# A change to a kernel

A Trainium2 kernel in raw Bass. Each change is traced through the code before it is run; then its result is given, and at the end why.

## The inputs

From the reference program:

~~~python
D_MODEL = 1024
BATCH = 1
SEQ = 512
DEPTH = 2
CHUNK = 64
Q_BLOCK = 128
HEAD_DIM = 64
D_MIX = D_MODEL
A_HEADS = 6
A_LEFT_CHUNKS = 8
A_REL_MAX = 128
A_NUM_REL = CHUNK + A_REL_MAX
B_HEADS = 5
IDX_HEADS = 8
IDX_DIM = 32
TOPK_MAX = 256
C_HEADS = 5
C_Q_RANK = 384
C_KV_RANK = 256
C_NOPE = 64
C_ROPE = 32
C_V = 64
D_FF = 2816
ROPE_THETA = 10000.0
EPS = 1e-6
NEG = -1e30
A_W = A_HEADS * HEAD_DIM
B_W = B_HEADS * HEAD_DIM
C_W = C_HEADS * C_V
IN_SIZES = (A_W, A_W, A_W, B_W, B_W, B_W, IDX_HEADS * IDX_DIM, IDX_DIM, IDX_HEADS,
            C_Q_RANK, C_KV_RANK, C_ROPE)
D_IN = 3 * A_W + 3 * B_W + IDX_HEADS * IDX_DIM + IDX_DIM + IDX_HEADS + C_Q_RANK + C_KV_RANK + C_ROPE
DEPTH_2 = 1
N_MEM = 256
FOX_HEADS = D_MODEL // HEAD_DIM
FOX_W = FOX_HEADS * HEAD_DIM
SB_HEADS = D_MODEL // HEAD_DIM
SB_W = SB_HEADS * HEAD_DIM
LRU_W = D_MODEL
LRU_BLOCKS = D_MODEL // HEAD_DIM
LRU_BW = LRU_W // LRU_BLOCKS
LRU_CONV = 4
LRU_C = 8.0
MEM_HEADS = 4
MEM_W = MEM_HEADS * MEM_HD
def setup_inputs(seed=0):
    out = dict(first_inputs(seed))
    for name, value in second_inputs(seed + 1).items():
        if name != "x":
            out[name + "_2"] = value
    return out
def setup_inputs(seed=0):
    import zlib
    import numpy as np
    out = dict(_drawn_inputs(seed))
    spreads = {}
    factors = {'ffn1_norm': 3.017,
     'mix_norm': 2.918,
     'a_rel_bias': 4.658,
     'c_q_norm': 8.0,
     'c_kv_norm': 8.0,
     'ffn2_norm': 3.848,
     'attn_norm_g_2': 6.161,
     'mem_norm_g_2': 8.0,
     'fox_q_norm_g_2': 8.0,
     'fox_k_norm_g_2': 8.0,
     'lru_conv_b_2': 4.781,
     'lru_b_a_2': 46.94,
     'lru_b_x_2': 40.879,
     'mem_q_norm_g_2': 8.0,
     'mem_k_norm_g_2': 8.0,
     'b_gate_2': 29.943,
     'ffn_norm_g_2': 14.202,
     'ffn_conv_b_2': 40.447}
    for name, (base, spread) in spreads.items():
        noise = np.random.default_rng([zlib.crc32(name.encode()), seed]).standard_normal(out[name].shape)
        drawn = base * np.exp(spread * noise) if base else spread * noise
        out[name] = __import__('jax').numpy.asarray(drawn.astype(out[name].dtype))
    for name, factor in factors.items():
        out[name] = (out[name] * factor).astype(out[name].dtype)
    return out
~~~

## The kernel

This version passes the check below. Parts that the changes do not touch are left out, as marked.

~~~python
from contextlib import ExitStack
import numpy as np
import concourse.bass as bass
from concourse import mybir
F32 = mybir.dt.float32
F32R = mybir.dt.float32r
ACT = mybir.ActivationFunctionType
ALU = mybir.AluOpType
P = 128
S = 512
D = 1024
KT = D // P
TT = S // P
LAYERS = 2
# ... lines 15 to 18 left out
NMEM = 256
# ... lines 20 to 29 left out
V_FFN1, V_MIX, V_CQ, V_CKV, V_FFN2, NVL = 0, 8, 16, 19, 21, 29
# ... lines 31 to 34 left out
U_GU, U_DN = 2 * FT, FT
# ... lines 36 to 40 left out
U_WO = U_UKV + 2
U_FFN2 = U_WO + KT
# ... lines 43 to 58 left out
U_UP2 = _u; _u += U_GU
# ... lines 60 to 62 left out
def build(nc, A, out, stage=99):
    ctx = ExitStack()
    def sem(name):
        return ctx.enter_context(nc.semaphore(name))
# ... lines 67 to 75 left out
    X = sb("x", [P, KT, S])
# ... lines 77 to 88 left out
    SG = sb("s_ring", [P, 2, S])
    GU = sb("gu_ring", [P, 2, S])
    T = sb("t_ring", [P, 2, 520])
    TMP = sb("tmp", [P, S])
    VL = sb("layer_vectors", [P, LAYERS, NVL])
    VC = sb("this_layers_vectors", [P, NVL])
    V2 = sb("block2_vectors", [P, NV2])
    RS = sb("root_mean_square", [P, 2, 8])
    RR = sb("its_reciprocal", [P, 2, 8])
# ... lines 98 to 104 left out
    B = [nc.alloc_psum_tensor(f"bank{i}", [P, S], F32) for i in range(8)]
    def c_block(i):
        return CON[:, i, :]
    raw_in = [sem(f"raw_in{i}") for i in range(RING)]
    w_hi = sem("w_hi")
# ... lines 110 to 116 stand in the diff
    nm_stat = sem("norm_summed")
    nm_rt = sem("norm_root")
    nm_rr = sem("norm_reciprocal")
# ... lines 120 to 126 stand in the diff
    gl_done = sem("gl_done")
    dn_done = sem("down_done")
    out_st = sem("out_stored")
    passed = sem("passed")
    def pass_wait(e):
        e.sem_inc(passed, 1)
# ... lines 133 to 136 left out
    def load(sp, q, c, dst, src):
        sp.wait_ge(w_lo, q * RING + (c + 1))
        pass_wait(sp)
        sp.dma_start(dst, src).then_inc(raw_in[slot(c)], 16)
    def load_cols(sp, q, c, w, c0, width=P):
        dst = raw_tile(c, KT, P)
        load(sp, q, c, dst if width == P else dst[:, :, 0:width],
             w[:, bass.ds(c0, width)].rearrange("(k p) c -> p k c", p=P))
    def hi(act, q, c):
# ... lines 146 to 149 left out
        act.activation(WH[:, slot(c), :], RAW[:, slot(c), :], ACT.Copy).then_inc(w_hi, 1)
    def lo(dve, q, c):
# ... lines 152 to 154 left out
        dve.tensor_tensor(WL[:, slot(c), :], RAW[:, slot(c), :], WH[:, slot(c), :].bitcast(F32),
                          ALU.subtract).then_inc(w_lo, 1)
    def products(pe, bank, c, cols, xh, xl, start=True, stop=True):
        return product3(pe, bank, WH[:, slot(c), cols], WL[:, slot(c), cols], xh, xl, start, stop)
    def product3(pe, bank, wh, wl, xh, xl, start, stop):
        pe.matmul(bank, wh, xh, start=start, stop=False)
        pe.matmul(bank, wl, xh, start=False, stop=False)
        return pe.matmul(bank, wh, xl, start=False, stop=stop)
    def split_ready(pe, q, c):
        pe.wait_ge(w_lo, q * RING + (c + 5))
    def norm_act(act, src, n, width, dim, t0, n0, ready, stat_bank, dst=None):
        act.drain()
        for k in range(n):
            ready(act, k)
            act.wait_ge(nm_stat, t0 + max(k + 1, 2))
            act.activation(SG[:, k % 2, 0:width], src(k), ACT.Square).then_inc(nm_sq, 1)
        act.wait_ge(nm_stat, t0 + (n + 2))
        act.activation(RS[:, 0, 0:width // P], stat_bank[:, 0:width // P], ACT.Sqrt,
                       bias=EPSC[:, 0:1], scale=1.0 / dim).then_inc(nm_rt, 1)
# ... lines 174 to 180 stand in the diff
            for t in range(width // P):
                last = pe.matmul(stat_bank[:, t:t + 1], SG[:, k % 2, t * P:(t + 1) * P], ONE[:, 0:1],
                                 start=(k == 0 and t == 0), stop=(k == n - 1), skip_group_check=True)
            last.then_inc(nm_stat, 1)
        pe.wait_ge(nm_rr, n0 + 1)
        for t in range(width // P):
# ... lines 187 to 208 stand in the diff
        return X[:, k, :]
    def ffn_sp(sp, q, c, wg, wu, wd):
# ... lines 211 to 215 left out
    def down_sp(sp, q, c, wd):
        def rows(qq, cc, k):
            load(sp, qq, cc, RAW[:, slot(cc), :], wd[bass.ds(k, P), :])
# ... lines 219 to 224 left out
    def down_split(split, e, q, c):
        split(e, q, c + AHEAD)
        with e.Fori(0, 4) as i:
            for t in range(4):
                split(e, q + i, c + 1 + t + AHEAD)
# ... lines 230 to 235 stand in the diff
                hi(act, q + i, c + 2 * t + AHEAD)
                act.wait_ge(w_used, (q + i) * RING + (c + 2 * t + 5))
                act.wait_ge(gu_done, j + 1)
                act.activation(SG[:, t, :], B[2 * t][:, :], ACT.Silu).then_inc(silu_done, 1)
                hi(act, q + i, c + 2 * t + 1 + AHEAD)
                act.wait_ge(gu_done, j + 3)
                act.activation(GH[:, i * 2 + t, :], GU[:, t, :], ACT.Copy).then_inc(gh_done, 1)
        down_split(hi, act, q + FT // 2, c)
    def ffn_dve(dve, q, c, f):
        with dve.Fori(0, FT // 2) as i:
            for t in range(2):
# ... lines 247 to 251 left out
                dve.wait_ge(gl_done, j + 1)
                dve.tensor_tensor(GU[:, t, :], SG[:, t, :], B[2 * t + 1][:, :], ALU.mult).then_inc(gu_done, 1)
        down_split(lo, dve, q + FT // 2, c)
    def x_update_dve(dve, f, scale, x0):
        for m in range(KT):
            dve.wait_ge(dn_done, f * KT + (m + 1))
            dve.scalar_tensor_tensor(x_tile(m), B[m][:, :], scale, x_tile(m), ALU.mult,
                                     ALU.add).then_inc(x_done, 1)
    def ffn_pool(pool, f):
        with pool.Fori(0, FT // 2) as i:
            for t in range(2):
                pool.wait_ge(gh_done, f * FT + i * 2 + (t + 1))
                pool.tensor_tensor(GL[:, i * 2 + t, :], GU[:, t, :], GH[:, i * 2 + t, :].bitcast(F32),
                                   ALU.subtract).then_inc(gl_done, 1)
    def ffn_pe(pe, q, c, f, h_ready):
        def tile(qq, cc, bank, ready=None):
            split_ready(pe, qq, cc)
            for k in range(KT):
                if ready:
                    ready(k)
# ... lines 272 to 284 stand in the diff
    def down_pe(pe, q, c, f):
        def rows(qq, cc, k, start=False, stop=False, order=range(KT)):
            split_ready(pe, qq, cc)
            for m in order:
                if start and m == 0:
                    pe.wait_ge(gu_done, f * FT + FT + 2)
                last = products(pe, B[m][:, :], cc, slice(m * P, (m + 1) * P), GH[:, k, :], GL[:, k, :],
# ... lines 292 to 294 left out
            if stop:
                pe.drain()
                pe.sem_inc(w_used, 1)
            else:
                last.then_inc(w_used, 1)
        pe.wait_ge(gl_done, f * FT + (FT - 1 + 2))
        rows(q, c, 0, start=True, order=[4, 5, 6, 7, 0, 1, 2, 3])
        pe.wait_ge(gl_done, f * FT + (FT + 2))
        pass_wait(pe)
# ... lines 304 to 319 left out
    CQH = g("c_q_hi", 42, [P, 3, S], F32R)
    CQL = g("c_q_lo", 48, [P, 3, S], F32R)
    CKH = g("c_kv_hi", 54, [P, 2, S], F32R)
    CKL = g("c_kv_lo", 58, [P, 2, S], F32R)
# ... lines 324 to 346 left out
    bm_ev = sem("bias_ready")
# ... lines 348 to 360 left out
    def item(unit, kind, dst, M=P, kt=KT, col=0, stride=P, scale=1.0, rows=None, cos=0, units=1):
# ... lines 362 to 396 left out
    def project_pe(pe, q, c, items, p0, r0, xh, xl, ready=None, width=S, hn0=0, post_ready=None):
        r = -1
        todo = {}
        for s in range(len(items) + 2):
            if s < len(items):
# ... lines 402 to 411 left out
                if unit_ends(items, s):
                    pe.drain()
                    pe.sem_inc(w_used, x["units"])
            if s - 2 >= 0 and s - 2 < len(items) and items[s - 2]["kind"] == "hnorm":
# ... lines 416 to 418 left out
                for t in range(width // P):
                    src = RR[:, rr % 2, t:t + 1].to_broadcast([P, P]) if nc_ == 1 else TMP[:, t * P:(t + 1) * P]
                    last = pe.transpose(B[4 + rr % 2][:, t * P:(t + 1) * P], src, c_block(C_ID))
                last.then_inc(post_mm, 1)
            if 1 <= s <= len(items) and items[s - 1]["kind"] not in ("copy", "skip"):
# ... lines 424 to 442 left out
                bank = B[4 + r % 2]
# ... lines 444 to 447 left out
                else:
                    src = T[0:M, r % 2, 0:S] if x["kind"] == "rope" else x["dst"][x["rows"]] \
# ... lines 450 to 453 left out
    def project_act(act, q, c, items, p0, r0, width=S, hn0=0, guard=None):
# ... lines 455 to 458 left out
        for s in range(len(items) + 1):
            if s < len(items):
# ... lines 461 to 463 left out
                M = x["M"]
                src = B[s % 4][0:M, 0:width]
                act.wait_ge(pj_mm, p0 + (s + 1))
                dst = x["dst"]
                if x["kind"] not in ("copy", "skip"):
                    r += 1
                if in_ring(x):
                    act.wait_ge(post_done, r0 + (r + 1))
                    dst = T[0:M, r % 2, 0:width]
                elif dst.shape[0] < M:
                    src = B[s % 4][x["rows"], 0:width]
# ... lines 475 to 494 left out
    def project_dve(dve, q, c, items, p0, r0, width=S, hn0=0):
        dve.drain()
        for s in range(len(items) + 2):
# ... lines 498 to 507 left out
            if 1 <= s <= len(items) and items[s - 1]["kind"] not in ("copy", "skip"):
# ... lines 509 to 522 left out
                bank = B[4 + r % 2]
                if x["kind"] == "v":
                    dve.tensor_copy(x["dst"], bank[:, 0:width // P * M].rearrange("p (t m) -> p t m", m=M)
                                    ).then_inc(post_done, 1)
# ... lines 527 to 529 left out
                src = T[0:M, r % 2, 0:S] if x["kind"] == "rope" else x["dst"][rows] \
                    if x["dst"].shape[0] == M else x["dst"]
                dst = x["dst"] if x["kind"] == "rope" else src
# ... lines 533 to 607 left out
    def step(i, width, qk, mask, v, out, group, kts=None):
# ... lines 609 to 611 left out
        for n, (h, low) in enumerate(heads):
# ... lines 613 to 642 left out
    def attend_pe(pe, steps, n0, y0, per_group=1, open_last=False, joined=False, hook=None):
# ... lines 644 to 680 left out
    def attend_act(act, steps, n0, y0, g0, y_of, per_group=1, open_last=False):
        act.drain()
        for n in range(len(steps) + 5):
            if n < len(steps):
                w = steps[n]["width"]
                act.wait_ge(smax_done, n0 + (n + 3))
# ... lines 687 to 689 left out
            if 2 <= n < len(steps) + 2:
                m = n - 2
                w = steps[m]["width"]
                act.wait_ge(tr_done, n0 + (m + 3))
                act.wait_ge(pv_done, n0 + (m + 1))
                act.activation(GU[:, m % 2, 0:w], B[2 + m % 2][:, 0:w], ACT.Copy).then_inc(pt_done, 1)
            group = take_heads(steps, n, open_last)
            if group is not None:
                act.wait_ge(o_done, g0 + (group + 1))
                for bank, dst_hi, dst_lo in y_of(group):
                    act.activation(dst_hi, B[bank][:, :], ACT.Copy).then_inc(y_hi, 1)
    def attend_dve(dve, steps, n0, y0, g0, y_of, per_group=1, open_last=False, hook=None):
        dve.drain()
        for n in range(len(steps) + 5):
            if n < len(steps):
# ... lines 705 to 708 left out
                dve.wait_ge(qk_done, n0 + (n + 1))
                dve.wait_ge(tr_done, n0 + (n + 1))
                pass_wait(dve)
# ... lines 712 to 714 left out
            if 1 <= n < len(steps) + 1:
                m = n - 1
                w = steps[m]["width"]
                dve.wait_ge(exp_done, n0 + (m + 1))
                dve.reciprocal(RSUM[:, m % 2:m % 2 + 1], SUM[:, m % 2:m % 2 + 1])
                dve.drain()
                dve.tensor_scalar(SG[:, m % 2, 0:w], SG[:, m % 2, 0:w], RSUM[:, m % 2:m % 2 + 1], None,
                                  ALU.mult).then_inc(nrm_done, 1)
            group = take_heads(steps, n, open_last)
            if group is not None:
                for a, (bank, dst_hi, dst_lo) in enumerate(y_of(group)):
                    dve.wait_ge(y_hi, y0 + (per_group * group + a + 1))
                    dve.tensor_tensor(dst_lo, B[bank][:, :], dst_hi.bitcast(F32), ALU.subtract).then_inc(y_lo, 1)
# ... lines 728 to 730 left out
    def bias_dma(pool, l, ext, r_ready):
        for h in range(6):
# ... lines 733 to 736 left out
            pass_wait(pool)
            pool.dma_start(T[:, h % 2, 0:S], bass.AP(ext.tensor, (l * 6 + h) * (5 * P), [[1, P], [1, S]])
                           ).then_inc(bm_in[h % 2], 16)
    def bias_pe(pe, l, h):
        pe.wait_ge(bm_in[h % 2], l * 48 + 16 * (h // 2 + 1))
        pe.wait_ge(bm_ev, l * 6 + (h + 1))
        pe.matmul(B[7][:, :], c_block(C_J), T[:, h % 2, 0:S], start=True, stop=True).then_inc(bm_mm, 1)
    def bias_dve(dve, l, h):
        dve.drain()
        dve.wait_ge(bm_mm, l * 6 + (h + 1))
        dve.tensor_tensor(BM[:, h % 2, :], B[7][:, :], MASK[:, :], ALU.add).then_inc(bm_ev, 1)
# ... lines 748 to 751 left out
    def out_pe(pe, q, c, x0, ready):
        for m in range(KT):
            split_ready(pe, q, c + m)
            if m >= 4:
                pe.wait_ge(x_done, x0 + (m - 3))
# ... lines 757 to 762 left out
    def out_dve(dve, q, c):
        dve.drain()
        for m in range(KT):
            lo(dve, q, c + m + AHEAD)
            dve.wait_ge(w_used, q * RING + (c + m + 5))
            dve.tensor_tensor(x_tile(m), B[m % 4][:, :], x_tile(m), ALU.add).then_inc(x_done, 1)
    QL = U_LAYER // RING
    N_T, N_N = 8 + 8 + 3 + 2 + 8, 5
# ... lines 771 to 773 left out
    def cq_tile(k):
        return CQR[:, k, :]
    def ckv_tile(k):
        return CKR0[:, :] if k == 0 else CKR1[:, :]
    cq_parts = (lambda k: CQH[:, k, :]), (lambda k: CQL[:, k, :])
    ckv_parts = (lambda k: CKH[:, k, :]), (lambda k: CKL[:, k, :])
    def wait_x(e, value):
        return lambda _, k: e.wait_ge(x_done, value + (k + 1))
# ... lines 782 to 788 left out
    def layer_act(act, l):
        q = l * QL
        norm_act(act, x_tile, KT, S, D, l * N_T, l * N_N, lambda e, k: e.wait_ge(x_done, l * XL + (k + 1)), B[0],
                 h_parts())
        ffn_act(act, q, 0, l * 2)
        norm_act(act, x_tile, KT, S, D, l * N_T + 8, l * N_N + 1,
                 lambda e, k: e.wait_ge(x_done, l * XL + (KT + k + 1)), B[0], h_parts())
        project_act(act, q, U_MIX, mix_items, l * N_ITEMS, l * N_POSTS)
        no_wait = lambda e, k: None
        norm_act(act, cq_tile, 3, S, 384, l * N_T + 16, l * N_N + 2, no_wait, B[6], cq_parts)
        norm_act(act, ckv_tile, 2, S, 256, l * N_T + 19, l * N_N + 3, no_wait, B[6], ckv_parts)
# ... lines 800 to 806 left out
        norm_act(act, x_tile, KT, S, D, l * N_T + 21, l * N_N + 4,
                 lambda e, k: e.wait_ge(x_done, l * XL + (2 * KT + k + 1)), B[4], h_parts())
        ffn_act(act, q, U_FFN2, l * 2 + 1)
# ... lines 810 to 825 stand in the diff
        def hook(e, n):
            if n % 4 == 2 and n // 4 + 1 < 6:
# ... lines 828 to 835 left out
        attend_dve(dve, c_steps, l * N_STEPS + N_A, l * 8, l * 8, layer_y, open_last=True, hook=hook_c)
        for _ in rounds:
# ... lines 838 to 882 stand in the diff
        def hook(e, n):
            if n % 4 == 1 and n // 4 + 1 < 6:
                bias_pe(e, l, n // 4 + 1)
        attend_pe(pe, a_steps, l * N_STEPS, l * 8, hook=hook)
        project_pe(pe, q, U_UQ, c_items, l * N_ITEMS + len(mix_items), l * N_POSTS + len(posts(mix_items)),
                   lambda k, s: (cq_parts if s < 5 else ckv_parts)[0](k),
                   lambda k, s: (cq_parts if s < 5 else ckv_parts)[1](k),
# ... lines 890 to 892 left out
        attend_pe(pe, c_steps, l * N_STEPS + N_A, l * 8, open_last=True)
# ... lines 894 to 900 stand in the diff
    MEMH = g("mem_hi", 16, [P, KT, NMEM], F32R)
    MEML = g("mem_lo", 32, [P, KT, NMEM], F32R)
    MEMK = g("mem_k", 48, [P, KT, NMEM])
    MEMV = g("mem_v", 56, [P, 2, D])
    MEMQT = g("mem_q", 64, [P, KT, S])
    MEMR = g("mem_raw", 80, [P, KT, NMEM])
# ... lines 907 to 928 left out
    mx_done = sem("branch_mixed")
# ... lines 930 to 954 left out
    lyl_done = sem("lru_y_lo")
# ... lines 956 to 958 left out
    cv_done = sem("ffn_conv_ready")
    C0, T0, N0 = BLOCK2, LAYERS * N_T, LAYERS * N_N
    P0, R0 = LAYERS * N_ITEMS, LAYERS * N_POSTS
    X0 = LAYERS * XL + KT
    mem_parts = (lambda k: MEMH[:, k, :]), (lambda k: MEML[:, k, :])
    def v2(col):
        return V2[:, col:col + 1]
# ... lines 966 to 996 left out
    mem_steps = [step(i, NMEM, [(MEMQT[:, 2 * h + a, i * P:(i + 1) * P], MEMK[:, 2 * h + a, :]) for a in range(2)],
                      MASK[:, 0:NMEM],
                      lambda kt, c, h=h: MEMV[:, kt, h * NMEM + c.start:h * NMEM + c.stop],
# ... lines 1000 to 1013 left out
    def branch_sp(sp, c, n):
        with sp.Fori(0, KT // 2) as i:
            for t in range(2):
# ... lines 1017 to 1022 stand in the diff
                hi(act, i, c + 2 * t + AHEAD)
                act.wait_ge(w_used, i * RING + (c + 2 * t + 5))
                act.wait_ge(mx_done, m + 1)
                act.activation(SG[:, t, :], B[2 * t][:, :], ACT.Sigmoid, bias=v2_at(i * 2 + (W_BG + n * KT + t))
                               ).then_inc(sg_done, 1)
                hi(act, i, c + 2 * t + 1 + AHEAD)
    def branch_dve(dve, c, b, n):
        dve.drain()
        with dve.Fori(0, KT // 2) as i:
            for t in range(2):
# ... lines 1033 to 1038 left out
                if b == 0:
                    dve.tensor_tensor(mixed, SG[:, t, :], B[2 * t + 1][:, :], ALU.mult).then_inc(mx_done, 1)
                else:
                    dve.tensor_tensor(GU[:, t, :], SG[:, t, :], B[2 * t + 1][:, :], ALU.mult).then_inc(mx_done, 1)
# ... lines 1043 to 1045 left out
    def branch_pe(pe, c, b, ready):
        hh, hl = h_parts()
        def tile(i, cc, bank, xh, xl):
            split_ready(pe, i, cc)
            for k in range(KT):
                last = products(pe, bank, cc, slice(k * P, (k + 1) * P), xh(k), xl(k), k == 0, k == KT - 1)
            last.then_inc(w_used, 1)
        ready(pe)
        pass_wait(pe)
        with pe.Fori(0, KT // 2) as i:
            for t in range(2):
# ... lines 1057 to 1059 left out
                pe.wait_ge(mx_done, m + 1)
# ... lines 1061 to 1068 left out
    def sb_pe(pe, s0, v0, y0):
        for n in range(len(sb_seq) + 6):
# ... lines 1071 to 1086 left out
            if n >= 3 and (n - 3) % 4 == 3 and (n - 3) < len(sb_seq):
# ... lines 1088 to 1096 left out
                if h % 2:
                    pe.drain()
                    pe.sem_inc(o_done, 1)
# ... lines 1100 to 1102 left out
    def sb_act(act, s0, v0, g0, y_of):
        act.drain()
        for n in range(len(sb_seq) + 9):
# ... lines 1106 to 1125 left out
            if group is not None:
                act.wait_ge(o_done, g0 + (group + 1))
                for bank, dst_hi, dst_lo in y_of(group):
                    act.activation(dst_hi, B[bank][:, :], ACT.Copy).then_inc(y_hi, 1)
    def sb_dve(dve, s0, y0, y_of):
        dve.drain()
        for n in range(len(sb_seq) + 9):
            if n < len(sb_seq):
# ... lines 1134 to 1138 left out
                dve.scalar_tensor_tensor(sb_span(SPL[:, h % 2, :], kt), B[n % 4][:, sb_cols(kt)], 0.0,
                                         SG[:, n % 2, 0:w], ALU.max, ALU.add).then_inc(sp_done, 1)
            group = sb_take(n)
            if group is not None:
                for bank, dst_hi, dst_lo in y_of(group):
                    dve.wait_ge(y_hi, y0 + (group + 1))
                    dve.tensor_tensor(dst_lo, B[bank][:, :], dst_hi.bitcast(F32), ALU.subtract).then_inc(y_lo, 1)
# ... lines 1146 to 1148 left out
    def sb_pool(pool, s0):
        for n, (h, kt) in enumerate(sb_seq):
            pool.wait_ge(sp_done, s0 + (n + 1))
            pass_wait(pool)
# ... lines 1153 to 1159 left out
    def lru_act(act, c):
        act.drain()
        with act.Fori(0, 4) as i:
            for t in range(2):
                hi(act, i, c + t + AHEAD)
                act.wait_ge(w_used, i * RING + (c + t + 5))
                act.activation(XP[:, t, 3:3 + S], B[t][:, :], ACT.Copy).then_inc(lx_done, 1)
# ... lines 1167 to 1183 left out
            for t in range(2):
                act.wait_ge(ly_done, i * 2 + (t + 1))
                act.activation(YH[:, i * 2 + t, :], GU[:, t, :], ACT.Copy).then_inc(lyh_done, 1)
    def lru_dve(dve, c):
# ... lines 1188 to 1213 left out
        dve.sem_inc(lam_d, 1)
        with dve.Fori(0, 4) as i:
# ... lines 1216 to 1237 left out
            for t in range(2):
# ... lines 1239 to 1243 left out
                dve.wait_ge(lyl_done, i * 2 + (t + 1))
                dve.tensor_tensor(GU[:, t, :], LR[:, t, :], LG[:, t, :], ALU.mult).then_inc(ly_done, 1)
    def lru_pool(pool):
        pool.wait_ge(cum_done, 2 * len(sb_seq))
        for name, dst in (("lru_w_a_2", BDA), ("lru_w_x_2", BDX)):
            pool.memset(dst[:, :, :], 0.0)
        pool.drain()
        with pool.Fori(0, 4) as i:
            pool.wait_ge(lr_done, i * 2 + 1)
            pass_wait(pool)
            for name, dst in (("lru_w_a_2", BDA), ("lru_w_x_2", BDX)):
                for b in range(2):
                    src = A[name].rearrange("(t two) d e -> two d t e", two=2)[b][:, bass.ds(i * 2, 2), :]
                    pool.dma_start(dst[64 * b:64 * b + 64, :, 64 * b:64 * b + 64], src).then_inc(bd_in, 16)
            for t in range(2):
                pool.wait_ge(lyh_done, i * 2 + (t + 1))
                pool.tensor_tensor(YL[:, i * 2 + t, :], GU[:, t, :], YH[:, i * 2 + t, :].bitcast(F32),
                                   ALU.subtract).then_inc(lyl_done, 1)
    def lru_pe(pe, c):
        hh, hl = h_parts()
        with pe.Fori(0, 4) as i:
# ... lines 1265 to 1272 left out
            for t in range(2):
# ... lines 1274 to 1277 left out
                pe.sem_inc(lr_done, 1)
    def up2_sp(sp, c):
        with sp.Fori(0, FT // 2) as i:
            for t in range(2):
# ... lines 1282 to 1287 stand in the diff
                hi(act, i, c + 2 * t + AHEAD)
                act.wait_ge(w_used, i * RING + (c + 2 * t + 5))
                act.wait_ge(cv_done, j + 1)
                act.activation(T[:, t, 2:2 + S], B[2 * t][:, :], ACT.Copy).then_inc(cg_done, 1)
                hi(act, i, c + 2 * t + 1 + AHEAD)
                act.wait_ge(cv_done, j + 3)
                act.activation(SG[:, t, :], SG[:, t, :], ACT.Silu).then_inc(silu_done, 1)
                act.wait_ge(gu_done, j + (f * FT + 3))
                act.activation(GH[:, i * 2 + t, :], GU[:, t, :], ACT.Copy).then_inc(gh_done, 1)
        down_split(hi, act, FT // 2, c)
    def up2_dve(dve, c, f):
        dve.memset(T[:, :, 0:2], 0.0)
        dve.drain()
        with dve.Fori(0, FT // 2) as i:
            for t in range(2):
# ... lines 1303 to 1305 left out
                dve.tensor_scalar(SG[:, t, :], T[:, t, 2:2 + S], v2_at(j + (W_FW + 2 * FT)), v2_at(j + W_FB),
                                  ALU.mult, ALU.add)
                for k in (1, 0):
                    dve.drain()
                    last = dve.scalar_tensor_tensor(SG[:, t, :], T[:, t, k:k + S], v2_at(j + (W_FW + k * FT)),
                                                    SG[:, t, :], ALU.mult, ALU.add)
                last.then_inc(cv_done, 1)
# ... lines 1313 to 1315 left out
                dve.wait_ge(gl_done, j + (f * FT + 1))
                dve.tensor_tensor(GU[:, t, :], SG[:, t, :], B[2 * t + 1][:, :], ALU.mult).then_inc(gu_done, 1)
# ... lines 1318 to 1335 stand in the diff
    FOX_C, SB_C = C0 + U_FOX, C0 + U_SB
    dram_f = nc.dram_tensor("forget_sums", (2, 16, S), F32, kind="Internal").ap()
    def block2_sp(sp):
        for m in range(16):
            load_cols(sp, 0, C0 + U_MEMKV + m, A["w_mem_kv_2"], m * P)
        for m in range(8):
            load_cols(sp, 0, C0 + U_MEMQ + m, A["w_in_2"], MEMQ + m * P)
        branch_sp(sp, C0 + U_BR["mem"], BRANCH["mem"])
        load_cols(sp, 0, C0 + U_FOXF, A["w_in_2"], FOXF, 16)
        for c, cols in ((FOX_C, (FOXQ, FOXK, FOXV)), (SB_C, (SBQ, SBK, SBV))):
            with sp.Fori(0, 2) as hb:
                for a, c0 in enumerate(cols):
                    for t in range(4):
                        load_cols(sp, hb * 3, c + 4 * a + t, A["w_in_2"], hb * (4 * P) + (c0 + t * P))
# ... lines 1350 to 1353 left out
        out_sp(sp, 0, C0 + U_OUT2, A["w_out_2"])
        up2_sp(sp, C0 + U_UP2)
        down_sp(sp, FT // 2, C0 + U_UP2, A["w_down_2"])
    def out_sp_last(sp):
        for m in range(KT):
            sp.wait_ge(x_done, X0 + KT + m + 1)
            sp.dma_start(out[m * P:(m + 1) * P, :], X[:, m, :]).then_inc(out_st, 16)
        sp.wait_ge(out_st, 16 * KT)
    def block2_act(act):
        norm_act(act, x_tile, KT, S, D, T0, N0, lambda e, k: e.wait_ge(x_done, X0 - KT + k + 1), B[0])
# ... lines 1364 to 1369 stand in the diff
        project_act(act, 0, C0 + U_MEMQ, memq_items, PQ, RQ, hn0=HQ)
        attend_act(act, mem_steps, SM, YM, GM, mem_y, per_group=2)
# ... lines 1372 to 1374 left out
        f = SG[0:16, 0, :]
        act.drain()
        act.activation(f, GU[0:16, 0, :], ACT.Abs)
# ... lines 1378 to 1382 left out
        pass_wait(act)
        with act.Fori(0, 2) as hb:
            project_act(act, hb * 3, FOX_C, fox_items, hb * 12 + PF, hb * 12 + RF, hn0=hb * 8 + HF_)
            attend_act(act, fox_steps, hb * 32 + SF, hb * 4 + YF, hb * 4 + GF, half_y(hb))
# ... lines 1387 to 1392 stand in the diff
        act.drain()
        act.activation(LT[:, 0, :], LT[:, 1, :], ACT.Exp, scale=-1.0).then_inc(lam_e, 1)
# ... lines 1395 to 1398 left out
        for k in range(KT):
            act.activation(HH[:, k, :], MIXED[:, k, :], ACT.Copy).then_inc(mh_done, 1)
        for m in range(KT):
            hi(act, 0, C0 + U_OUT2 + m + AHEAD)
        norm_act(act, x_tile, KT, S, D, T0 + 24, N0 + 3, lambda e, k: e.wait_ge(x_done, X0 + k + 1), B[4],
# ... lines 1404 to 1415 stand in the diff
        branch_dve(dve, C0 + U_BR["mem"], 0, BRANCH["mem"])
        lo(dve, 0, C0 + U_FOXF + AHEAD)
        y, f, s = GU[0:16, 0, :], GU[0:16, 1, :], TMP[0:16, :]
        dve.memset(FQ[:, :, :], 1.0)
        dve.memset(FK[:, :, :], 1.0)
        dve.memset(SG[0:16, 1, :], 1.0)
# ... lines 1422 to 1425 left out
        dve.scalar_tensor_tensor(s, y, 0.0, SG[0:16, 0, :], ALU.min, ALU.subtract)
        dve.drain()
        dve.tensor_tensor_scan(f, SG[0:16, 1, :], s, 0.0, ALU.mult, ALU.add)
        dve.drain()
        dve.tensor_scalar(s, f, -1.0, None, ALU.mult).then_inc(ff_f, 1)
# ... lines 1431 to 1441 left out
        dve.sem_inc(ml_done, 1)
        for k in range(KT):
            dve.wait_ge(mh_done, k + 1)
# ... lines 1445 to 1460 stand in the diff
        pool.wait_ge(ff_st, 32)
        with pool.Fori(0, 2) as hb:
            pool.wait_ge(pv_done, hb * 32 + (SF + 2))
            pass_wait(pool)
            for a, dst in enumerate((FQ, FK)):
                for c in range(2):
                    pool.dma_start(dst[a:P:32, c, :], dram_f[a, bass.ds(hb * 8 + 4 * c, 4), :]).then_inc(fq_in, 16)
# ... lines 1468 to 1474 stand in the diff
        h_of = (lambda k, s: hh(k)), (lambda k, s: hl(k))
        norm_pe(pe, KT, S, T0, N0, B[0], B[1])
# ... lines 1477 to 1483 stand in the diff
        attend_pe(pe, mem_steps, SM, YM, per_group=2)
# ... lines 1485 to 1492 left out
        pe.sem_inc(w_used, 1)
        pe.wait_ge(ff_y, 1)
        pass_wait(pe)
        with pe.Fori(0, 2) as hb:
# ... lines 1497 to 1499 left out
            pass_wait(pe)
            attend_pe(pe, fox_steps, hb * 32 + SF, hb * 4 + YF)
        branch_pe(pe, C0 + U_BR["fox"], 1, lambda e: e.wait_ge(y_lo, YS + 2))
        with pe.Fori(0, 2) as hb:
# ... lines 1504 to 1506 left out
            pass_wait(pe)
            sb_pe(pe, hb * 32, hb * 8, hb * 4 + YS)
        branch_pe(pe, C0 + U_BR["sb"], 2, lambda e: e.wait_ge(y_lo, YS + 8 + 2))
        lru_pe(pe, C0 + U_LRU)
# ... lines 1511 to 1522 stand in the diff
        with sp.Fori(0, LAYERS) as l:
            layer_sp(sp, l)
        block2_sp(sp)
# ... lines 1526 to 1536 stand in the diff
            layer_act(act, l)
        block2_act(act)
# ... lines 1539 to 1545 stand in the diff
        dve.memset(IND[:, :], 0.0)
        dve.memset(MASK[:, :], 0.0)
# ... lines 1548 to 1553 left out
        dve.sem_inc(setup, 1)
        for c in range(AHEAD):
            lo(dve, 0, c)
        with dve.Fori(0, LAYERS) as l:
            layer_dve(dve, l)
# ... lines 1559 to 1565 stand in the diff
        block2_pool(pool)
    @block.tensor
    def _(pe):
        for s, n in ((w_used, RING), (nm_stat, 2), (tr_done, 2), (pv_done, 2), (hn_st, 2), (sbv_done, 1), (lr_done, 1)):
            pe.sem_inc(s, n)
# ... lines 1571 to 1636 left out
~~~

## The check

Each version is built for the chip and then run in the instruction-level simulator with its race detector on. The run must end, and the outputs must be finite and agree with the reference within bounds. A version can fail by a data race, a semaphore race, a deadlock, NaN or inf, wrong values, a read of memory that it has not written, or a refusal by the build. The simulator fills memory that was never written with NaN and refuses most reads of bytes that still belong to an earlier tile. The race detector takes semaphore waits and drains, with what follows from them, as order. Queue order serves between TensorE's matmuls and transposes, except in the row-tile case below; on another engine it does not order a compute instruction's write after an earlier compute instruction's read, whatever the distance. It also counts as data races, when nothing orders them, two engines on one PSUM bank and 32-partition quadrant, reads included; two matmuls from different row tiles of one tiling mode into one bank and quadrant; and two Pool instructions in which different Q7 cores both read or both write the same 16 partitions, the cores being counted from each operand's start partition. A wait on an engine's compute instruction covers its earlier compute instructions. Most reads of SBUF or PSUM bytes last written under another tensor's name are refused, padding included.

## Change 1, to the kernel above

~~~diff
--- before.py
+++ after.py
@@ -110,7 +110,7 @@
     w_lo = sem("w_lo")
     w_used = sem("w_used")
     con_in = sem("con_in")
-    x_in = sem("x_in")
+    x_in = [sem(f"x_in{k}") for k in range(KT)]
     x_done = sem("x_done")
     setup = sem("setup")
     nm_sq = sem("norm_squared")
@@ -120,7 +120,8 @@
     nm_bc = sem("norm_broadcast")
     nm_hf = sem("norm_scaled")
     nm_hi = sem("norm_hi")
-    nm_lo = sem("norm_lo")
+    nm_lo_even = sem("norm_lo_even")
+    nm_lo_odd = sem("norm_lo_odd")
     silu_done = sem("silu_done")
     gu_done = sem("gu_done")
     gh_done = sem("gh_done")
@@ -174,7 +175,7 @@
         if dst is not None:
             for k in range(n):
                 act.wait_ge(nm_hf, t0 + (k + 1))
-                act.activation(dst[0](k), GU[:, k % 2, 0:width], ACT.Copy).then_inc(nm_hi, 1)
+                act.activation(dst[0](k), scaled_tile(k, n, width), ACT.Copy).then_inc(nm_hi, 1)
     def norm_pe(pe, n, width, t0, n0, stat_bank, bc_bank):
         for k in range(n):
             pe.wait_ge(nm_sq, t0 + (k + 1))
@@ -187,22 +188,43 @@
             last = pe.transpose(bc_bank[:, t * P:(t + 1) * P], RR[:, 0, t:t + 1].to_broadcast([P, P]),
                                 c_block(C_ID))
         last.then_inc(nm_bc, 1)
-    def norm_dve(dve, src, n, width, gain, t0, n0, bc_bank, in_place=False):
+    def scaled_tile(k, n, width):
+        return (SG if n == KT and k % 4 >= 2 else GU)[:, k % 2, 0:width]
+    def norm_dve(dve, src, n, width, gain, t0, n0, bc_bank, dst=None):
+        def low(k):
+            dve.wait_ge(nm_hi, t0 + (k + 1))
+            dve.tensor_tensor(dst[1](k), scaled_tile(k, n, width), dst[0](k).bitcast(F32),
+                              ALU.subtract).then_inc(nm_lo_even, 1)
         dve.drain()
         dve.wait_ge(nm_rt, n0 + 1)
         dve.reciprocal(RR[:, 0, 0:width // P], RS[:, 0, 0:width // P]).then_inc(nm_rr, 1)
+        if n < KT:
+            normed(dve, n0 - 1, 1)
         dve.wait_ge(nm_bc, n0 + 1)
         for k in range(n):
-            if not in_place:
-                dve.wait_ge(nm_lo, t0 + max(k + 1, 2))
-            dst = src(k) if in_place else GU[:, k % 2, 0:width]
-            dve.scalar_tensor_tensor(dst, src(k), gain(k), bc_bank[:, 0:width], ALU.mult,
+            scaled = scaled_tile(k, n, width) if dst else src(k)
+            ring = 4 if n == KT else 2
+            if dst and k >= ring:
+                normed(dve, n0, k - ring)
+            dve.scalar_tensor_tensor(scaled, src(k), gain(k), bc_bank[:, 0:width], ALU.mult,
                                      ALU.mult).then_inc(nm_hf, 1)
-    def norm_pool(pool, n, width, t0, dst):
-        for k in range(n):
+            if dst and k % 2:
+                low(k - 1)
+        if dst and n % 2:
+            low(n - 1)
+        padding(dve, nm_lo_even, (n + 1) // 2 if dst else 0)
+    def norm_pool(pool, n, t0, dst, width=S):
+        for k in range(1, n, 2):
             pool.wait_ge(nm_hi, t0 + (k + 1))
-            pool.tensor_tensor(dst[1](k), GU[:, k % 2, 0:width], dst[0](k).bitcast(F32),
-                               ALU.subtract).then_inc(nm_lo, 1)
+            pool.tensor_tensor(dst[1](k), scaled_tile(k, n, width), dst[0](k).bitcast(F32),
+                               ALU.subtract).then_inc(nm_lo_odd, 1)
+        padding(pool, nm_lo_odd, n // 2)
+    def padding(e, sem_, counted):
+        if counted < KT // 2:
+            e.drain()
+            e.sem_inc(sem_, KT // 2 - counted)
+    def normed(e, n0, k):
+        e.wait_ge(nm_lo_odd if k % 2 else nm_lo_even, n0 * (KT // 2) + (k // 2 + 1))
     def h_parts():
         return (lambda k: HH[:, k, :]), (lambda k: HL[:, k, :])
     def x_tile(k):
@@ -230,6 +252,7 @@
         for t in range(5):
             split(e, q, c + 17 + t + AHEAD)
     def ffn_act(act, q, c, f):
+        act.preload_act_table(ACT.Silu)
         with act.Fori(0, FT // 2) as i:
             for t in range(2):
                 j = f * FT + i * 2 + t
@@ -272,13 +295,11 @@
                 last = products(pe, bank, cc, slice(k * P, (k + 1) * P), HH[:, k, :], HL[:, k, :],
                                 k == 0, k == KT - 1)
             last.then_inc(w_used, 1)
-        h_ready(pe, KT - 1)
-        pass_wait(pe)
         with pe.Fori(0, FT // 2) as i:
             for t in range(2):
                 j = f * FT + i * 2 + t
                 pe.wait_ge(silu_done, j + 1)
-                tile(q + i, c + 2 * t, B[2 * t][:, :])
+                tile(q + i, c + 2 * t, B[2 * t][:, :], None if t else lambda k: h_ready(pe, k))
                 pe.wait_ge(gu_done, j + 1)
                 tile(q + i, c + 2 * t + 1, B[2 * t + 1][:, :])
         down_pe(pe, q + FT // 2, c, f)
@@ -810,16 +831,15 @@
     def layer_dve(dve, l):
         q = l * QL
         dve.tensor_copy(VC[:, :], VL[:, bass.ds(l, 1), :].rearrange("p a c -> p (a c)"))
-        norm_dve(dve, x_tile, KT, S, lambda k: VC[:, V_FFN1 + k:V_FFN1 + k + 1], l * N_T, l * N_N, B[1])
+        norm_dve(dve, x_tile, KT, S, lambda k: VC[:, V_FFN1 + k:V_FFN1 + k + 1], l * N_T, l * N_N, B[1], h_parts())
         ffn_dve(dve, q, 0, l * 2)
         x_update_dve(dve, l * 2, 0.5, 0)
-        norm_dve(dve, x_tile, KT, S, lambda k: VC[:, V_MIX + k:V_MIX + k + 1], l * N_T + 8, l * N_N + 1, B[1])
+        norm_dve(dve, x_tile, KT, S, lambda k: VC[:, V_MIX + k:V_MIX + k + 1], l * N_T + 8, l * N_N + 1, B[1], h_parts())
         dve.wait_ge(rope_in, l * 16 + 16)
         pass_wait(dve)
         project_dve(dve, q, U_MIX, mix_items, l * N_ITEMS, l * N_POSTS)
-        norm_dve(dve, cq_tile, 3, S, lambda k: VC[:, V_CQ + k:V_CQ + k + 1], l * N_T + 16, l * N_N + 2, B[7])
-        norm_dve(dve, ckv_tile, 2, S, lambda k: VC[:, V_CKV + k:V_CKV + k + 1], l * N_T + 19, l * N_N + 3, B[7])
-        dve.wait_ge(nm_lo, l * N_T + (21 + 2))
+        norm_dve(dve, cq_tile, 3, S, lambda k: VC[:, V_CQ + k:V_CQ + k + 1], l * N_T + 16, l * N_N + 2, B[7], cq_parts)
+        norm_dve(dve, ckv_tile, 2, S, lambda k: VC[:, V_CKV + k:V_CKV + k + 1], l * N_T + 19, l * N_N + 3, B[7], ckv_parts)
         score_dve(dve, l * N_SC)
         rounds = select_rounds(dve)
         bias_dve(dve, l, 0)
@@ -838,45 +858,46 @@
             pass
         attend_dve(dve, b_steps, l * N_STEPS + (N_A + N_C), l * 8, l * 8, layer_y)
         out_dve(dve, q, U_WO)
-        norm_dve(dve, x_tile, KT, S, lambda k: VC[:, V_FFN2 + k:V_FFN2 + k + 1], l * N_T + 21, l * N_N + 4, B[5])
+        norm_dve(dve, x_tile, KT, S, lambda k: VC[:, V_FFN2 + k:V_FFN2 + k + 1], l * N_T + 21, l * N_N + 4, B[5], h_parts())
         ffn_dve(dve, q, U_FFN2, l * 2 + 1)
         x_update_dve(dve, l * 2 + 1, 0.5, 0)
         dve.drain()
     def layer_pool(pool, l):
-        norm_pool(pool, KT, S, l * N_T, h_parts())
+        norm_pool(pool, KT, l * N_T, h_parts())
         ffn_pool(pool, l * 2)
         pool.wait_ge(dn_done, l * 16 + 8)
         pass_wait(pool)
         pool.dma_start(ROPE[:, :, :], A["rope"].rearrange("p (a s) -> p a s", s=S)).then_inc(rope_in, 16)
-        norm_pool(pool, KT, S, l * N_T + 8, h_parts())
+        norm_pool(pool, KT, l * N_T + 8, h_parts())
         pool.wait_ge(post_done, l * N_POSTS + (N_IK + 3))
         pass_wait(pool)
         for n in range(1, 4):
             pool.dma_start(IKT[32 * n:32 * n + 32, :], IKT[0:32, :]).then_inc(ik_in, 16)
-        norm_pool(pool, 3, S, l * N_T + 16, cq_parts)
-        norm_pool(pool, 2, S, l * N_T + 19, ckv_parts)
+        norm_pool(pool, 3, l * N_T + 16, cq_parts)
+        norm_pool(pool, 2, l * N_T + 19, ckv_parts)
         bias_dma(pool, l, A["bias_ext"],
                  lambda e: e.wait_ge(post_done, l * N_POSTS + (len(posts(mix_items)) + 2)))
         pool.wait_ge(smax_done, l * N_STEPS + (N_A + 2))
         pass_wait(pool)
         for h in range(1, 5):
             pool.tensor_copy(KC[64:96, h, :], KC[64:96, 0, :]).then_inc(kr_done, 1)
-        norm_pool(pool, KT, S, l * N_T + 21, h_parts())
+        norm_pool(pool, KT, l * N_T + 21, h_parts())
         ffn_pool(pool, l * 2 + 1)
     def layer_pe(pe, l):
         q = l * QL
         hh, hl = h_parts()
         norm_pe(pe, KT, S, l * N_T, l * N_N, B[0], B[1])
-        ffn_pe(pe, q, 0, l * 2, lambda e, k: e.wait_ge(nm_lo, l * N_T + (k + 3)))
+        ffn_pe(pe, q, 0, l * 2, lambda e, k: normed(e, l * N_N, k))
         norm_pe(pe, KT, S, l * N_T + 8, l * N_N + 1, B[0], B[1])
         project_pe(pe, q, U_MIX, mix_items, l * N_ITEMS, l * N_POSTS,
                    lambda k, s: hh(k), lambda k, s: hl(k),
-                   ready=lambda e, k: e.wait_ge(nm_lo, l * N_T + (8 + k + 3)))
+                   ready=lambda e, k: normed(e, l * N_N + 1, k))
         norm_pe(pe, 3, S, l * N_T + 16, l * N_N + 2, B[6], B[7])
         norm_pe(pe, 2, S, l * N_T + 19, l * N_N + 3, B[6], B[7])
         pe.wait_ge(post_done, l * N_POSTS + (len(posts(mix_items)) + 2))
         pe.wait_ge(ik_in, l * 48 + 48)
-        pe.wait_ge(nm_lo, l * N_T + (21 + 2))
+        for k in range(2):
+            normed(pe, l * N_N + 3, k)
         score_pe(pe, l * N_SC)
         pe.wait_ge(sc_rl, l * N_SC + (N_SC + 2))
         bias_pe(pe, l, 0)
@@ -894,7 +915,7 @@
         attend_pe(pe, b_steps, l * N_STEPS + (N_A + N_C), l * 8, joined=True)
         out_pe(pe, q, U_WO, l * XL + 2 * KT, lambda e, k: e.wait_ge(y_lo, l * 8 + (8 + 2)))
         norm_pe(pe, KT, S, l * N_T + 21, l * N_N + 4, B[4], B[5])
-        ffn_pe(pe, q, U_FFN2, l * 2 + 1, lambda e, k: e.wait_ge(nm_lo, l * N_T + (21 + k + 3)))
+        ffn_pe(pe, q, U_FFN2, l * 2 + 1, lambda e, k: normed(e, l * N_N + 4, k))
     MIXED = g("mixed", 0, [P, KT, S])
     YH = g("branch_hi", 16, [P, KT, S], F32R)
     YL = g("branch_lo", 32, [P, KT, S], F32R)
@@ -1017,6 +1038,7 @@
                 load_cols(sp, i, c + 2 * t, A["w_in_2"], i * (2 * P) + (GATE + n * D + t * P))
                 load_cols(sp, i, c + 2 * t + 1, A["w_branch_2"][n], i * (2 * P) + t * P)
     def branch_act(act, c, b, n):
+        act.preload_act_table(ACT.Sigmoid)
         with act.Fori(0, KT // 2) as i:
             for t in range(2):
                 m = i * 2 + (b * KT + t)
@@ -1282,6 +1304,7 @@
                 load_cols(sp, i, c + 2 * t, A["w_up_2"], i * (2 * P) + t * P)
                 load_cols(sp, i, c + 2 * t + 1, A["w_up_2"], i * (2 * P) + (FF + t * P))
     def up2_act(act, c, f):
+        act.preload_act_table(ACT.Silu)
         with act.Fori(0, FT // 2) as i:
             for t in range(2):
                 j = i * 2 + t
@@ -1318,18 +1341,18 @@
         down_split(lo, dve, FT // 2, c)
     def up2_pe(pe, c, f, h_ready):
         hh, hl = h_parts()
-        def tile(i, cc, bank):
+        def tile(i, cc, bank, ready=None):
             split_ready(pe, i, cc)
             for k in range(KT):
+                if ready:
+                    ready(k)
                 last = products(pe, bank, cc, slice(k * P, (k + 1) * P), hh(k), hl(k), k == 0, k == KT - 1)
             last.then_inc(w_used, 1)
-        h_ready(pe, KT - 1)
-        pass_wait(pe)
         with pe.Fori(0, FT // 2) as i:
             for t in range(2):
                 j = i * 2 + t
                 pe.wait_ge(cg_done, j + 1)
-                tile(i, c + 2 * t, B[2 * t][:, :])
+                tile(i, c + 2 * t, B[2 * t][:, :], None if t else lambda k: h_ready(pe, k))
                 pe.wait_ge(gu_done, j + (f * FT + 1))
                 tile(i, c + 2 * t + 1, B[2 * t + 1][:, :])
         down_pe(pe, FT // 2, c, f)
@@ -1364,6 +1387,8 @@
         act.wait_ge(nm_hf, T0 + KT)
         act.sem_inc(nm_hi, KT)
         norm_act(act, x_tile, KT, S, D, T0 + 8, N0 + 1, lambda e, k: None, B[0], h_parts())
+        for k in (KT - 2, KT - 1):
+            normed(act, N0 + 1, k)
         norm_act(act, lambda k: MEMR[:, k, :], KT, NMEM, D, T0 + 16, N0 + 2,
                  lambda e, k: e.wait_ge(mem_in, 16), B[0], mem_parts)
         project_act(act, 0, C0 + U_MEMKV, memkv_items, PM, RM, width=NMEM, hn0=HM)
@@ -1387,6 +1412,7 @@
         branch_act(act, C0 + U_BR["fox"], 1, BRANCH["fox"])
         with act.Fori(0, 2) as hb:
             project_act(act, hb * 3, SB_C, sb_items, hb * 12 + PS, hb * 4 + RB)
+            act.preload_act_table_set("natural_log_exp_and_others")
             sb_act(act, hb * 32, hb * 8, hb * 4 + GS, half_y(hb))
         branch_act(act, C0 + U_BR["sb"], 2, BRANCH["sb"])
         act.activation(LT[:, 1, :], V2[:, W_LAM:W_LAM + 8], ACT.Abs)
@@ -1404,12 +1430,12 @@
                  h_parts())
         up2_act(act, C0 + U_UP2, 4)
     def block2_dve(dve):
-        norm_dve(dve, x_tile, KT, S, lambda k: v2(W_FINAL + k), T0, N0, B[1], in_place=True)
-        norm_dve(dve, x_tile, KT, S, lambda k: v2(W_ATTN + k), T0 + 8, N0 + 1, B[1])
+        norm_dve(dve, x_tile, KT, S, lambda k: v2(W_FINAL + k), T0, N0, B[1])
+        norm_dve(dve, x_tile, KT, S, lambda k: v2(W_ATTN + k), T0 + 8, N0 + 1, B[1], h_parts())
         dve.tensor_scalar(V2[:, W_FQ:W_FQ + 1], V2[:, W_FQ:W_FQ + 1], 0.125, None, ALU.mult)
         dve.tensor_scalar(V2[:, W_MQ:W_MQ + 2], V2[:, W_MQ:W_MQ + 2], 0.0625, None, ALU.mult)
         dve.tensor_copy(MASK[:, S - P:S], c_block(C_CAUSAL))
-        norm_dve(dve, lambda k: MEMR[:, k, :], KT, NMEM, lambda k: v2(W_MEM + k), T0 + 16, N0 + 2, B[1])
+        norm_dve(dve, lambda k: MEMR[:, k, :], KT, NMEM, lambda k: v2(W_MEM + k), T0 + 16, N0 + 2, B[1], mem_parts)
         project_dve(dve, 0, C0 + U_MEMKV, memkv_items, PM, RM, width=NMEM, hn0=HM)
         project_dve(dve, 0, C0 + U_MEMQ, memq_items, PQ, RQ, hn0=HQ)
         attend_dve(dve, mem_steps, SM, YM, GM, mem_y, per_group=2)
@@ -1445,16 +1471,15 @@
             dve.tensor_tensor(HL[:, k, :], MIXED[:, k, :], HH[:, k, :].bitcast(F32), ALU.subtract
                               ).then_inc(ml_done, 1)
         out_dve(dve, 0, C0 + U_OUT2)
-        norm_dve(dve, x_tile, KT, S, lambda k: v2(W_FFN + k), T0 + 24, N0 + 3, B[5])
+        norm_dve(dve, x_tile, KT, S, lambda k: v2(W_FFN + k), T0 + 24, N0 + 3, B[5], h_parts())
         up2_dve(dve, C0 + U_UP2, 4)
         x_update_dve(dve, 4, 1.0, 0)
     def block2_pool(pool):
         pool.wait_ge(dn_done, 4 * KT)
         pool.dma_start(MEMR[:, :, :], A["memT"].rearrange("(k p) s -> p k s", p=P)).then_inc(mem_in, 16)
-        pool.wait_ge(nm_hi, T0 + KT)
-        pool.sem_inc(nm_lo, KT)
-        norm_pool(pool, KT, S, T0 + 8, h_parts())
-        norm_pool(pool, KT, NMEM, T0 + 16, mem_parts)
+        padding(pool, nm_lo_odd, 0)
+        norm_pool(pool, KT, T0 + 8, h_parts())
+        norm_pool(pool, KT, T0 + 16, mem_parts, NMEM)
         pool.wait_ge(ff_f, 1)
         pool.dma_start(dram_f[0], GU[0:16, 1, :]).then_inc(ff_st, 16)
         pool.dma_start(dram_f[1], TMP[0:16, :]).then_inc(ff_st, 16)
@@ -1468,7 +1493,7 @@
         with pool.Fori(0, 2) as hb:
             sb_pool(pool, hb * 32)
         lru_pool(pool)
-        norm_pool(pool, KT, S, T0 + 24, h_parts())
+        norm_pool(pool, KT, T0 + 24, h_parts())
         ffn_pool(pool, 4)
     def block2_pe(pe):
         hh, hl = h_parts()
@@ -1477,7 +1502,7 @@
         norm_pe(pe, KT, S, T0 + 8, N0 + 1, B[0], B[1])
         norm_pe(pe, KT, NMEM, T0 + 16, N0 + 2, B[0], B[1])
         project_pe(pe, 0, C0 + U_MEMKV, memkv_items, PM, RM, lambda k, s: mem_parts[0](k),
-                   lambda k, s: mem_parts[1](k), ready=lambda e, k: e.wait_ge(nm_lo, T0 + 16 + k + 3),
+                   lambda k, s: mem_parts[1](k), ready=lambda e, k: normed(e, N0 + 2, k),
                    width=NMEM, hn0=HM)
         project_pe(pe, 0, C0 + U_MEMQ, memq_items, PQ, RQ, *h_of, hn0=HQ)
         pe.wait_ge(post_done, RF + 2)
@@ -1511,12 +1536,11 @@
         branch_pe(pe, C0 + U_BR["lru"], 3, lambda e: e.wait_ge(lyl_done, KT + 2))
         out_pe(pe, 0, C0 + U_OUT2, X0, lambda e, k: e.wait_ge(ml_done, k + 2))
         norm_pe(pe, KT, S, T0 + 24, N0 + 3, B[4], B[5])
-        up2_pe(pe, C0 + U_UP2, 4, lambda e, k: e.wait_ge(nm_lo, T0 + 24 + k + 3))
+        up2_pe(pe, C0 + U_UP2, 4, lambda e, k: normed(e, N0 + 3, k))
     block = ctx.enter_context(nc.Block())
     credits = {}
     @block.sync
     def _(sp):
-        sp.dma_start(X[:, :, :], A["xT"].rearrange("(k p) s -> p k s", p=P)).then_inc(x_in, 16)
         sp.dma_start(CON[:, :, :], A["con"].rearrange("p (c f) -> p c f", f=P)).then_inc(con_in, 16)
         sp.dma_start(VL[:, :, :], A["vl"].rearrange("l p c -> p l c")).then_inc(con_in, 16)
         sp.dma_start(V2[:, :], A["v2"]).then_inc(con_in, 16)
@@ -1526,11 +1550,15 @@
         out_sp_last(sp)
     @block.scalar
     def _(act):
+        for k in range(KT):
+            act.dma_start(X[:, k, :], A["xT"][k * P:(k + 1) * P, :]).then_inc(x_in[k], 16)
         for s, n in ((silu_done, 2), (pj_ev, 4), (sc_rl, 2), (pt_done, 2), (sg_done, 2), (wt_done, 4),
                      (lx_done, 4), (cg_done, 2)):
             act.sem_inc(s, n)
-        act.wait_ge(x_in, 16)
         act.wait_ge(setup, 1)
+        for k in range(KT):
+            act.wait_ge(x_in[k], 16)
+            act.sem_inc(x_done, 1)
         for c in range(AHEAD):
             hi(act, 0, c)
         with act.Fori(0, LAYERS) as l:
@@ -1539,7 +1567,7 @@
     @block.vector
     def _(dve):
         for s, n in ((w_lo, RING), (gu_done, 2), (post_done, 2), (sc_acc, 2), (smax_done, 2), (y_lo, 2),
-                     (bm_ev, 1), (x_done, KT), (mx_done, 2), (cv_done, 2)):
+                     (bm_ev, 1), (mx_done, 2), (cv_done, 2)):
             dve.sem_inc(s, n)
         dve.memset(ONE[:, :], 1.0)
         dve.memset(EPSC[:, :], EPS)
@@ -1559,7 +1587,7 @@
         block2_dve(dve)
     @block.gpsimd
     def _(pool):
-        for s, n in ((nm_lo, 2), (gl_done, 2), (lyl_done, 2)):
+        for s, n in ((gl_done, 2), (lyl_done, 2)):
             pool.sem_inc(s, n)
         with pool.Fori(0, LAYERS) as l:
             layer_pool(pool, l)
~~~

### Trace

1. Hunks in order.
- `x_in` becomes eight semaphores; `nm_lo` splits into `nm_lo_even` and `nm_lo_odd`.
- `norm_act` copies hi from `scaled_tile`: SG when `n == KT and k % 4 >= 2`, else GU.
- `norm_dve` writes a 4-slot ring (GU0, GU1, SG0, SG1) and computes the even lows. `norm_pool` does odd k. `padding` and `normed` are new.
- Table preloads in `ffn_act`, `branch_act`, `up2_act` and before `sb_act`.
- `ffn_pe`, `up2_pe`: the `h_ready` wait moves into the Fori loop, per k.
- `layer_dve` passes dst and loses `wait_ge(nm_lo, l * N_T + 23)`; `layer_pe` uses `normed`.
- `block2_act` gains two `normed` waits; `block2_pool` gains `padding(pool, nm_lo_odd, 0)`.
- X loads as eight DMAs from ACT, which now gives the first 8 `x_done`; the DVE and Pool credits go.

2. Counts. Each norm adds 4 to each semaphore. n=8: evens 4 lows, odds 4. n=3: evens low(0), low(2), pad 2; odds one, pad 3. n=2: 1+3 on each. In-place norm N0=10: DVE pads 4, Pool pads 4. `normed(n0,k)` waits for n0·4 + k//2 + 1, so layer 0, norm 1, k=7 waits for odd ≥ 8, its last increment. The totals agree.

3. Ring reuse on DVE, n=8. Order: s0, s1, low0, s2, s3, low2, normed(0), s4, normed(1), s5, low4, normed(2), s6, normed(3), s7, low6. s4 overwrites GU0 after even ≥ base+1 (low0, which waited for `nm_hi` t0+1, so ACT's read is covered). s5 follows Pool's k=1, s6 follows low2, s7 follows Pool's k=3. ACT copy k needs only `nm_hf` k+1, issued before low(k), so no cycle forms. low(k) reads s(k)'s output through the chain `nm_hf`→`nm_hi`.

4. SG as a scaled slot against the same norm's squares. s2 writes SG0 after `wait_ge(nm_bc, n0 + 1)`, which follows PE's stat matmuls and ACT's squares. Closed by that line.

5. SG readers against the next ACT writer. low6 reads SG0 and Pool k=7 reads SG1.
- FFN: Silu t=0 waits for `w_used` from the tile that ran `h_ready` for k=0..7, which covers both.
- Mix norm: the cq squares follow `project_act`, whose `pj_mm` waits follow PE's `ready`. The line applying `ready` is left out.
- Block 2, N0+1 to N0+2: the new `normed(act, N0 + 1, k)` for k=6,7 waits for even ≥ 48 and odd ≥ 48.
- `up2_dve` writes SG; the waits at 1303–1305 are left out, and `cg_done` there would chain back to PE's tile.

6. GU at a norm's start, after `max(k + 1, 2)` is gone. For n=8 in block 2, norm N0+2's s0 writes GU0 and s1 writes GU1, last read by Pool k=5. ACT's odd ≥ 48 wait precedes the squares, which lead to `nm_rt`, which DVE waits on. After an FFN, `dn_done` follows `gl_done`, so Pool's GU reads are covered. For n<KT, `normed(dve, n0 - 1, 1)`: cq waits for odd ≥ 5 only, but `project_dve` has followed PE's projections, which needed k=7. ckv waits for odd ≥ 9, cq's Pool k=1 read of GU1. cq's low2 read of GU0 is covered by `dve.drain()`. cq k=2 waits for normed(0) with ring 2.

7. The removed `wait_ge(nm_lo, 23)` before `score_dve`. It ordered DVE after Pool's ckv read of GU1. PE keeps `normed(pe, l * N_N + 3, k)` (even ≥ 13, odd ≥ 13) before `score_pe`. `score_dve` and `select_rounds` are left out, so whether DVE writes GU1 before a PE-derived wait cannot be read. Pool's cq k=1 precedes its ckv k=1, so the wait on the later instruction covers Pool's part of CQL.

8. Can a wait be met by different increments? Every value has one engine as source. Within a norm the real increments come first and the padding follows a `drain`. odd ≥ 9 is reached by cq's k=1 alone, then the pad jumps to 12. Is the pad ordered against waiters? Pool pads 9→12 while DVE may still sit at `wait ≥ 9`; the increment that first satisfies it is unique. `padding(pool, nm_lo_odd, 0)` runs without the old `nm_hi` wait and takes odd 40→44. It follows `pool.wait_ge(dn_done, 4 * KT)`, after PE's last waits for ≥ 40. The drain comes after the MEMR `dma_start`, and nothing depends on it covering the DMA; ACT waits for `mem_in`.

9. `h_ready` inside Fori. The wait values are l·20 + const, independent of i. On trip 0 they block; on trips 1 to 10 they are already passed. They interleave with matmuls into B[0], started at k=0. B[0] was the stat bank, read by Sqrt before `nm_rt`, and normed(0) follows that. B[1] is the broadcast bank, read by s0..s7. Tile t=0's second call writes B[1] after normed(7), which follows Pool k=7, `nm_hi` 8 and s7. For norm 4, banks B[4] and B[5] are not touched by the loop; B[0] was last read by `out_dve` at m=4, before the square k=4. The removed `pass_wait(pe)` only incremented `passed`, and no printed line waits on it. Whether the builder accepts eight expression waits per trip is not shown.

10. `x_done`. ACT increments 1..8 after each `x_in[k]` reaches 16, one semaphore per DMA, as the Trainium skill's "DMA: Bandwidth & Descriptors" advises for DMAs in flight together. Can DVE's increments mix in? Its first is `x_update_dve`, after `dn_done`, far behind ACT's program point. ACT's own wait `x_done ≥ k+1` is met by its own increments. DVE reads X after `nm_rt`, which ACT gives after all `x_in` waits. A plain DMA from ACT is legal.

11. In-place norm N0. dst is None, so `scaled = src(k)` and no ring wait applies, as before. ACT waits `nm_hf ≥ T0 + KT` before the next squares; in fact the counted value is T0+8, the last in-place write.

12. Operands. DVE low writes F32R tiles from an F32 slot and `bitcast(F32)`, the form of `lo`. All operands are SBUF starting at partition 0. SG and GU are read under their own names after DVE writes them. With width NMEM, `[:, k % 2, 0:256]` is in bounds. The preloads change no memory; their builder methods are not shown.

13. Weighing. No printed line gives a certain fault. The riskiest new access is the SG slot read by low6 and Pool k=7 against ACT's next squares, closed in block 2 by `normed(act, N0 + 1, k)` and elsewhere by PE's `h_ready` chain. The open points are the dropped DVE wait before `score_dve` and the builder's handling of the preloads and in-loop waits. The forecast is a pass, with a data race as the next likeliest outcome.

Verdict before the run: it passes the check (chance of passing: 66 in 100).

### Result

The version passed the check.

## Why change 1 passed

A near version failed with a semaphore race:

~~~text
SemaphoreRace: DVE (I-5694) waits for semaphore $126 norm_lo_odd >= 9, which can be met by Pool (I-8946) (incremented it to 9) and also by Pool (I-8947) (incremented it to 12): on hardware the wait may pass after either.
~~~

From that version to this one:

~~~diff
--- before.py
+++ after.py
@@ -222,4 +222,5 @@
     def padding(e, sem_, counted):
         if counted < KT // 2:
+            e.drain()
             e.sem_inc(sem_, KT // 2 - counted)
     def normed(e, n0, k):
~~~

The weakest place is `padding`, which tops each norm up to `KT // 2` = 4 counts.

In layer 0 the cq norm has n=3 and n0=2, so `nm_lo_odd` starts at 8. Pool's one subtract, k=1, reads `GU[:, 1]` and takes it to 9; the pad adds 4 − 1 = 3, giving 12. These match I-8946 and I-8947. The DVE wait I-5694 fits `normed(dve, n0 - 1, 1)` in the ckv norm: 2·4 + 0 + 1 = 9. It guards ckv's k=1 write to `GU[:, 1]`.

The rule comes from the message: an increment that a wait does not count, and that could also meet it in place of one that it counts, must be ordered after the wait or after the increments that it counts. The Trainium skill's "PSUM — Partial Sum Buffer" agrees. It states that an increment on a trailing sequencer instruction can fire once earlier work is dispatched, before it completes, and that a drain waits until the engine is idle. It says this of a nop; a bare `sem_inc` is likely of the same class.

Without the drain the pad could land first, 8 to 11, and release DVE while Pool still reads the slot (not run on a chip). `e.drain()` before `e.sem_inc(sem_, KT // 2 - counted)` holds the pad until the subtract has finished, so only the subtract reaches 9.

The trace in hindsight. Step 8 decided it: it asked whether different increments could meet a wait, noted that "the padding follows a `drain`", and traced odd ≥ 9 with the jump to 12, the very wait of the near failure. Step 13 then ranked the SG slot as the riskiest access and left the drain unnamed.

Steps 5 (the `ready` line, the `up2_dve` waits), 7 (`score_dve`, `select_rounds`), 9 (in-loop waits) and 12 (preloads) rested on left-out lines or unseen builder behaviour; the `cg_done` chain in step 5 was a guess. The result settles these for the check: the build accepted the preloads and in-loop waits, and dropping the wait before `score_dve` raised no race.

To carry over. Where a change pads a counting semaphore with a bare `sem_inc` after instructions that increment it through `then_inc`, check that a drain, or a wait that covers those instructions, stands before the pad, or that the pad is ordered after each wait that does not count it, and test each waited value against the count that results if the pad lands first.
